# A change to a kernel

A Trainium2 kernel in Tile. Each change is traced through the code before it is run; then its result is given, and at the end why.

## The inputs

From the reference program:

~~~python
D_MODEL = 1024
BATCH = 1
SEQ = 256
DEPTH = 2
GRID_W = 64
CTX_LEN = 256
EPS = 1e-6
ROPE_BASE = 10000.0
Q_BLOCK = 128
F32 = jnp.float32
ML_HEADS = 4
ML_DH = 64
ML_W = ML_HEADS * ML_DH
ML_CHUNK = 128
ML_COLS = 4 * ML_W + 4 * ML_HEADS
MLA_HEADS = 4
MLA_Q_RANK = 192
MLA_KV_RANK = 128
MLA_NOPE = 64
MLA_ROPE = 32
MLA_V = 64
MLA_W = MLA_HEADS * MLA_V
MLA_COLS = MLA_Q_RANK + MLA_KV_RANK + MLA_ROPE
SW_HEADS = 4
SW_KV_HEADS = 2
SW_DH = 64
SW_WINDOW = 128
SW_BLOCK = 128
SW_W = SW_HEADS * SW_DH
SW_COLS = (SW_HEADS + 2 * SW_KV_HEADS) * SW_DH
LRU_W = 256
LRU_BLOCKS = 4
LRU_BW = LRU_W // LRU_BLOCKS
LRU_CONV = 4
LRU_C = 8.0
LRU_COLS = 2 * LRU_W
D_IN = ML_COLS + MLA_COLS + SW_COLS + LRU_COLS
D_MIX = ML_W + MLA_W + SW_W + LRU_W
COL_SPLITS = (ML_COLS, ML_COLS + MLA_COLS, ML_COLS + MLA_COLS + SW_COLS)
D_FF = 2816
N_EXPERTS = 8
TOP_K = 2
D_FF_EXPERT = 3584
kernel_name = 'hybrid_mlstm_mla_swa_rglru_moe_dit'
~~~

The reference program's inputs, by name, type and shape:

~~~text
x: float32 [1, 256, 1024]
c: float32 [1, 1024]
ctx: float32 [1, 256, 1024]
c_ctx: float32 [1024]
ada_w: float32 [2, 1024, 6144]
ada_b: float32 [2, 6144]
norm_mix: float32 [2, 1024]
norm_ffn: float32 [2, 1024]
w_in: float32 [2, 1024, 2416]
w_out: float32 [2, 1024, 1024]
ml_gate_b: float32 [2, 16]
ml_out_norm: float32 [2, 256]
mla_q_norm: float32 [2, 192]
mla_w_uq: float32 [2, 192, 384]
mla_kv_norm: float32 [2, 128]
mla_w_ukv: float32 [2, 128, 512]
mla_q_gain: float32 [2, 96]
mla_k_gain: float32 [2, 96]
sw_q_gain: float32 [2, 64]
sw_k_gain: float32 [2, 64]
sw_sink: float32 [2, 4]
lru_conv_w: float32 [2, 4, 256]
lru_conv_b: float32 [2, 256]
lru_wa: float32 [2, 2, 4, 64, 64]
lru_ba: float32 [2, 2, 256]
lru_wx: float32 [2, 2, 4, 64, 64]
lru_bx: float32 [2, 2, 256]
lru_lam: float32 [2, 2, 256]
ffn_w13: float32 [1, 1024, 5632]
ffn_w2: float32 [1, 2816, 1024]
moe_router: float32 [1, 1024, 8]
moe_router_b: float32 [1, 8]
moe_w13: float32 [1, 8, 1024, 7168]
moe_w2: float32 [1, 8, 3584, 1024]
~~~

## The kernel

This version passes the check below. Parts that the changes do not touch are left out, as marked.

~~~python
from contextlib import ExitStack, contextmanager
from itertools import chain
import numpy as np
import concourse.bass as bass
import concourse.tile as tile
from concourse import mybir
F32 = mybir.dt.float32
F32R = mybir.dt.float32r
I32 = mybir.dt.int32
AF = mybir.ActivationFunctionType
OP = mybir.AluOpType
AX = mybir.AxisListType
PSUM = bass.MemoryType.PSUM
D = 1024
KD = 8
NT = 512
CT, LT = slice(0, 256), slice(256, 512)
SEGS = (CT, LT)
EPS = 1e-6
D_FF = 2816
FE = 3584
NE = 8
FIRST = 0
SLOTS = {7: (128,), 0: (128, 32), 1: (128,), 2: (64,), 3: (64,), 4: (64,), 5: (64,), 6: (32,)}
BEYOND = ((0, 160, 128), (1, 128, 128), (2, 64, 128), (3, 64, 64), (4, 64, 64), (5, 64, 64), (6, 32, 64), (7, 128, 128))
CONST_COLS = {
# ... lines 27 to 31 left out
OFF, SPAN = {}, {}
# ... lines 33 to 39 left out
NCONST = _o
def shape_constants():
    c = np.zeros((128, NCONST), np.float32)
    def put(name, a):
        _, _, o, w = OFF[name]
        c[:a.shape[0], o:o + w] = a
# ... lines 46 to 55 left out
    def rope(dim):
        nf = dim // 4
        fr = (np.float32(10000.0) ** (-np.arange(nf, dtype=np.float32) / np.float32(nf))).astype(np.float32)
        cs = np.ones((4, 128, dim), np.float32)
        sn = np.zeros((4, 128, dim), np.float32)
        for h, q in enumerate((rows, cols)):
            a = q.astype(np.float32)[:, None] * fr[None, :]
            co, si = np.cos(a), np.sin(a)
            o = h * dim // 2
            cs[2:, :, o:o + dim // 2] = np.concatenate([co, co], 1).reshape(2, 128, -1)
            sn[2:, :, o:o + dim // 2] = np.concatenate([-si, si], 1).reshape(2, 128, -1)
        return [x.transpose(1, 0, 2).reshape(128, -1) for x in (cs, sn)]
# ... lines 68 to 71 left out
    put("fold", np.tile(np.eye(32), (4, 1)))
# ... lines 73 to 79 left out
    put("iota", np.tile(np.arange(320), (128, 1)))
    put("idx8", np.tile(np.arange(8), (128, 1)))
    put("rev8", np.tile(8 - np.arange(8), (128, 1)))
    put("tri8", np.tile((np.arange(8)[None, :] < np.arange(8)[:, None]).reshape(1, 64), (128, 1)))
    return c
def overlap(gens, n):
    live = []
    gens = list(gens)
    i = 0
    while gens or live:
        if gens and i % n == 0:
            live.append(gens.pop(0))
        i += 1
        for g in list(live):
            if next(g, live) is live:
                live.remove(g)
        yield
class Parts:
    def __init__(self, tiles, n):
        self.tiles, self.n = tiles, n
    def run(self, k, n):
        return self.tiles[k // self.n][:, k % self.n:k % self.n + n]
    def __getitem__(self, ix):
        _, k, *rest = ix
        return self.tiles[k // self.n][(slice(None), k % self.n, *rest)]
class Net:
    def __init__(self, tc, I, out, dbg=None, stage=99):
        self.tc, self.nc, self.I, self.out, self.dbg, self.stage = tc, tc.nc, I, out, dbg or {}, stage
        self.es = ExitStack()
        self.cp = self.es.enter_context(tc.tile_pool(name="const", bufs=1))
        self.cst = {}
        self.bg, self.aside = [], set()
        self.n = self.nload = self.phase = 0
        self.spare = None
    @contextmanager
    def psum(self, name, **tags):
        with self.tc.tile_pool(name=name, bufs=1, space=PSUM) as self.ps:
            self.banks = tags
            yield
    def dump(self, name, ap, rows=None):
        if name in self.dbg:
            dst = self.dbg[name]
            self.nc.sync.dma_start(dst, ap)
    def C(self, name):
        g, o, _, w = OFF[name]
        return self.cst[g][:, o:o + w]
    def load_consts(self, group, mk):
        a, b = SPAN[group]
        self.cst[group] = mk("c_" + group, (128, b - a))
        (self.nc.scalar if group == "base" else self.nc.sync).dma_start(self.cst[group], self.I["consts"][:, a:b])
    def bank(self, tag="A"):
        self.n += 1
        if tag not in self.banks:
            tag = next(iter(self.banks))
        return self.ps.tile([128, 512], F32, name=f"bank{tag}{self.n}", tag=tag, bufs=self.banks[tag])
    def load_w(self, shape, name, *parts):
        _, K, W = shape
        n = min(K, self.load // W)
        rs = []
        for k in range(0, K, n):
# ... lines 140 to 143 left out
            else:
                r = self.wp.tile([128, m, W], F32, name=name, tag="raw", bufs=self.nraw)
# ... lines 146 to 149 left out
    def split_w(self, raw, shape, name):
        _, K, W = shape
        n = min(K, self.piece // W)
        his, los = [], []
        with self.tc.high_priority(offset=self.ahead):
            for k in range(0, K, n):
                hi = self.wp.tile([128, n, W], F32R, name=name + "h", tag="whi", bufs=self.nhl)
                lo = self.wp.tile([128, n, W], F32R, name=name + "l", tag="wlo", bufs=self.nhl)
# ... lines 158 to 176 left out
    def weights(self, shape, name, src):
        with self.tc.high_priority(offset=self.ahead):
            r = self.load_w(shape, name, (slice(None), src))
        return self.split_w(r, shape, name)
    def setup(self):
        nc, cp, I = self.nc, self.cp, self.I
# ... lines 183 to 188 left out
        self.load_consts("base", lambda n, s: cp.tile(list(s), F32, name=n))
# ... lines 190 to 194 left out
        self.ident = self.C("ident")
        b = self.bank()
        nc.tensor.transpose(b[:, 0:16], p0, self.ident[0:16, 0:16])
        sl = self.sl = self.cp.tile([128, 16], F32, name="sl")
        self.stat = self.mp.tile([128, 8, 32], F32, name="stat")
# ... lines 200 to 208 left out
        self.pc1 = cp.tile([128, 128], F32, name="pc1")
# ... lines 210 to 212 left out
        self.mod = [cp.tile([128, 48, 2], F32, name=f"mod{l}") for l in range(2)]
        self.amod = {}
    def params(self):
        nc, cp, I = self.nc, self.cp, self.I
# ... lines 217 to 230 left out
        self.pc2 = cp.tile([128, 128], F32, name="pc2")
        self.rowp = cp.tile([128, 2, 196], F32, name="rowp")
# ... lines 233 to 244 left out
    def load_x(self):
        nc, cp = self.nc, self.cp
        xs = [cp.tile([128, 4, NT], F32, name=f"xT{k}") for k in range(2)]
        self.xT, self.dead = [xs[k // 4][:, k % 4] for k in range(KD)], xs[1]
        self.ssq = cp.tile([128, NT], F32, name="ssq")
# ... lines 250 to 255 left out
        self.tsq = cp.tile([128, 4], F32, name="tsq")
        part = cp.tile([128, 4, 2], F32, name="tsqp")
# ... lines 258 to 271 left out
        src = self.I["ada_w"][l, :, g * 1024:(g + 1) * 1024].rearrange("(k p) c -> p k c", p=128)
        rs, b = {}, None
        def own(eng):
            return self.tc.issue_after(self.anchor(eng)) if aside else ExitStack()
        def mark(ins):
            if aside:
                self.aside.add(ins.ins.name)
        def load(k):
            r = rs[k] = mk("adaw", (128, 1024))
            with own(nc.sync) if aside else self.tc.high_priority(offset=2000):
                mark(nc.sync.dma_start(r, src[:, k]))
# ... lines 283 to 317 left out
        src = self.I["ada_w"][l, :, n * 512:(n + 1) * 512].rearrange("(k p) c -> p k c", p=128)
# ... lines 319 to 333 left out
        for _ in range(lag):
# ... lines 335 to 343 left out
        for _ in range(lag):
# ... lines 345 to 360 left out
    def beside(self, gen, rate):
        self.bg.append([gen, rate if isinstance(rate, tuple) else (rate, rate), 0.0])
    def anchor(self, eng):
        for i in reversed(self.nc.cur_bb.bb.instructions):
            if i.engine == eng.engine and i.name not in self.aside:
                return i
    def tick(self, n=1.0):
        self.made = self.anchor(self.nc.vector)
        for q in list(self.bg):
            q[2] += q[1][self.phase] * n
            while q[2] >= 1:
                q[2] -= 1
                if next(q[0], self) is self:
                    self.bg.remove(q)
                    break
    def finish(self):
        for q in self.bg:
            for _ in q[0]:
                pass
        self.bg = []
    def scale_mod(self, l, which, ns=2, ks=slice(0, 8)):
        if (l, which) not in self.amod:
            self.amod[l, which] = self.cp.tile([128, 8, 2], F32, name=f"am{l}{which}")
        a = self.amod[l, which][:, ks, 0:ns]
        o, g = 8 + 24 * which, l * 64 + 8 * which
        g = self.pc1[:, g:g + 8][:, ks].unsqueeze(2).to_broadcast([128, ks.stop - ks.start, ns])
        self.nc.vector.scalar_tensor_tensor(a, self.mod[l][:, o:o + 8, 0:ns][:, ks], 1.0, g, op0=OP.add, op1=OP.mult)
# ... lines 388 to 403 left out
    def split_h(self, k, h, mk):
        nc = self.nc
        hi, lo = mk(f"hh{k}", F32R), mk(f"hl{k}", F32R)
        nc.scalar.activation(hi, h, AF.Copy)
        nc.vector.tensor_tensor(lo, h, hi.bitcast(F32), op=OP.subtract)
        self.hh.append(hi)
        self.hl.append(lo)
# ... lines 411 to 446 left out
        def modulated(u):
            self.scale_mod(0, 0, ks=slice(4 * u, 4 * u + 4))
            for k in range(4 * u, 4 * u + 4):
                for s in range(2):
                    v, a, b = xn[k][:, SEGS[s]], self.amod[0, 0][:, k, 1 - s:2 - s], self.mod[0][:, k, 1 - s:2 - s]
                    if s:
                        nc.scalar.activation(v, v, AF.Identity, scale=a, bias=b)
                    else:
                        nc.vector.tensor_scalar(v, v, a, b, op0=OP.mult, op1=OP.add)
                self.split_h(k, xn[k], mk)
        raw = lambda n, sh: self.T4(n, sh) if n == "adaw" else self.T2(n, shape=sh)
        scale, shift = (self.ada(0, g, raw, tag, 0, False) for g, tag in ((1, "C"), (0, "A")))
        for _ in range(8):
# ... lines 460 to 464 left out
        for _ in range(8):
            next(shift)
        for _ in chain(scale, shift):
# ... lines 468 to 471 left out
    def square_x(self, k, c0=0):
        nc = self.nc
        if k == 0:
            nc.scalar.activation(self.ssq[:, c0:], self.xT[k][:, c0:], AF.Square)
            return
        sq = self.wp.tile([128, NT], F32, name="sqx", tag="sqx", bufs=1)
        if k == 7:
            self.sq7 = sq
        for c in SEGS:
            if c.start >= c0:
                nc.scalar.activation(sq[:, c], self.xT[k][:, c], AF.Square)
        if k < 7:
            nc.vector.tensor_tensor(self.ssq[:, c0:], self.ssq[:, c0:], sq[:, c0:], op=OP.add)
    def mm3(self, out, whi, wlo, hhi, hlo, start, stop):
        t = self.nc.tensor
        t.matmul(out, lhsT=whi, rhs=hhi, start=start, stop=False)
        t.matmul(out, lhsT=whi, rhs=hlo, start=False, stop=False)
        t.matmul(out, lhsT=wlo, rhs=hhi, start=False, stop=stop)
    N4, N6 = 5, 4
    def T2(self, name, dt=F32, shape=(128, NT)):
        return self.mp.tile(list(shape), dt, name=name, tag="t2", bufs=self.N2)
    def T4(self, name, shape):
        return self.mp.tile(list(shape), F32, name=name, tag="t4", bufs=self.N4)
    def T6(self, name, shape):
        return self.mp.tile(list(shape), F32, name=name, tag="t6", bufs=self.N6)
    def win_unit(self, l, segs, name):
        W = sum(w for _, _, w in segs)
        with self.tc.high_priority(offset=self.ahead):
            r = self.load_w([128, 8, W], name,
                            *[(slice(o, o + w),
                               self.I["w_in"][l, :, c:c + w].rearrange("(k p) c -> p k c", p=128)) for o, c, w in segs])
        return self.split_w(r, [128, 8, W], name)
    def proj_T(self, w, a, b, c0=0):
        hi, lo = w
        bk = self.bank()
        for k in range(KD):
            self.mm3(bk[0:b - a, c0:], hi[:, k, a:b], lo[:, k, a:b], self.hh[k][:, c0:], self.hl[k][:, c0:],
                     k == 0, k == KD - 1)
        self.tick()
        return bk
    def proj_T2(self, w):
        hi, lo = w
        bs = [self.bank() for _ in range(2)]
        for k in range(KD):
            for c, b in enumerate(bs):
                s = slice(c * 128, c * 128 + 128)
                t, x, y = self.nc.tensor, self.hh[k], self.hl[k]
                t.matmul(b, lhsT=hi[:, k, s], rhs=x, start=(k == 0), stop=False)
                t.matmul(b, lhsT=lo[:, k, s], rhs=x, start=False, stop=False)
                t.matmul(b, lhsT=hi[:, k, s], rhs=y, start=False, stop=(k == KD - 1))
        self.tick(2)
        return bs
    def proj_N(self, w, t, W):
        hi, lo = w
        bk = self.bank()
        T = self.nc.tensor
        s = slice(t * 128, (t + 1) * 128)
        for k in range(KD):
            T.matmul(bk[:, :W], lhsT=self.hh[k][:, s], rhs=hi[:, k, :], start=(k == 0), stop=False)
            T.matmul(bk[:, :W], lhsT=self.hh[k][:, s], rhs=lo[:, k, :], start=False, stop=False)
            T.matmul(bk[:, :W], lhsT=self.hl[k][:, s], rhs=hi[:, k, :], start=False, stop=(k == KD - 1))
        self.tick(0.5)
        return bk
    def emit_y(self, i, y, c0):
        nc = self.nc
        hi, lo = (self.yp(f"y{p}{i}", F32R, (128, NT - c0)) for p in "hl")
        nc.scalar.activation(hi, y[:, c0:], AF.Copy)
        nc.vector.tensor_tensor(lo, y[:, c0:], hi.bitcast(F32), op=OP.subtract)
        self.yh[i], self.yl[i] = hi, lo
    def rstd(self, out, ss, dim):
        V = self.nc.vector
        n = ss.shape[-1]
        x, u = (self.mp.tile([128, n], F32, name=f"nw{i}", tag=f"nw{i}", bufs=2) for i in range(2))
        yi = self.mp.tile([128, n], I32, name="nwi", tag="nwi", bufs=2)
# ... lines 546 to 553 left out
    def tables(self, l):
        nc, mp = self.nc, self.mp
# ... lines 556 to 559 left out
        sw = mp.tile([128, 192], F32, name="gsw")
# ... lines 561 to 565 left out
        self.tab = mp.tile([128, 2, 4, 192], F32, name="tab")
# ... lines 567 to 570 left out
    def mlstm_gates(self, l, gs):
        nc, mp = self.nc, self.mp
# ... lines 573 to 579 left out
        V = nc.vector
# ... lines 581 to 584 left out
        one = self.C("ones")[0:32, 0:1]
        def scan(dst, d0, d1, init, op0, op1):
            V.tensor_tensor_scan(dst[0:32], d0(0, None), d1(0, None), init, op0=op0, op1=op1)
            r = dst[32:64]
            V.tensor_tensor_scan(r[:, CT][:, ::-1], d0(1, CT), d1(1, CT), init, op0=op0, op1=op1)
            V.tensor_tensor_scan(r[:, LT][:, ::-1], d0(1, LT), d1(1, LT), r[:, 0:1], op0=op0, op1=op1)
        def view(t):
            return lambda d, s: t[0:32] if d == 0 else t[32:64, s][:, ::-1]
# ... lines 593 to 602 left out
        self.acol = mp.tile([128, 4, 64], F32, name="acol")
        self.emcol = mp.tile([128, 4, 64], F32, name="emcol")
# ... lines 605 to 609 left out
    def mlstm_consts(self):
        nc, mp = self.nc, self.mp
        self.selr = mp.tile([64, 64], F32R, name="selr")
        self.identr = mp.tile([128, 128], F32R, name="identr")
        self.maskr = mp.tile([128, 2, 2, 128], F32R, name="maskr")
        with self.tc.issue_after(self.made):
            nc.vector.tensor_copy(self.selr, self.ident[0:64, 0:64])
            nc.vector.tensor_copy(self.identr, self.ident)
            for d in range(2):
                for i in range(2):
                    nc.vector.tensor_copy(self.maskr[:, d, i], self.C("mask_b" if d else "mask_f"))
    def mlstm(self, l, full):
        nc, mp = self.nc, self.mp
        V = nc.vector
# ... lines 624 to 639 left out
        def runs(d, s, ts):
            ts = list(ts)
            out = []
            for t in ts:
                if out and out[-1][1] == t:
                    out[-1][1] = t + 1
                else:
                    out.append([t, t + 1])
            return [(a, z, *place[d, s, a]) for a, z in out]
        def decays(h):
            E = Es[h] = [self.T2(f"E{i}") for i in range(len(rows))]
# ... lines 651 to 666 left out
        def products(h):
            E = Es[h]
            hp = slice(64 * (h % 2), 64 * (h % 2) + 64)
            for s in range(4):
                yield
                lo = max(t0, 2 * (s // 2)) * 128
                st = self.bank("B")
                nc.tensor.matmul(st[:, lo:], lhsT=self.kT[h // 2][hp, s * 128:(s + 1) * 128], rhs=self.qT[h // 2][hp, lo:],
                                 start=True, stop=True)
                for d in range(2):
                    for a, z, i, o in runs(d, s, see[d][s]):
                        e = E[i][:, o * 128:(o + z - a) * 128]
                        V.tensor_tensor(e, st[:, a * 128:z * 128], e, op=OP.mult)
        def values(h):
            E = Es[h]
            for d in range(2):
# ... lines 683 to 692 left out
                den = mp.tile([128, nt], F32, name="den", tag="den", bufs=4)
# ... lines 694 to 699 left out
                else:
                    tmp = mp.tile([128, nt, 64], F32, name="htmp", tag="htmp", bufs=2)
# ... lines 702 to 721 left out
        ss = mp.tile([128, nt * 4], F32, name="hss")
# ... lines 723 to 735 left out
    def items(self, i0, full, heads, sink=None):
        return [dict(i0=i0, h=h, head=hd, t=t, w=256 if t < 2 else 512, sink=sink, last=t == 3)
                for h, hd in enumerate(heads) for t in ((0, 1, 2, 3) if full else (2, 3))]
    def attend(self, items, full):
        nc, mp = self.nc, self.mp
        V = nc.vector
        c0 = 0 if full else 256
        obs = {}
        def scores(q):
# ... lines 745 to 753 left out
            nm = mp.tile([128, 4], F32, name="nm", tag="nm", bufs=8)
# ... lines 755 to 761 left out
            P = q["P"] = self.T2("P")
# ... lines 763 to 768 left out
        def turn(q, i):
            w = q["w"]
            b = self.bank("A")
            for s in range(0, w, 128):
                nc.tensor.transpose(b[:, s:s + 128], q["P"][:, s:s + 128], self.ident)
            pt = q["PT"] = self.T2("PT")
            if i % 2:
                nc.scalar.activation(pt[:, :w], b[:, :w], AF.Copy)
            else:
                V.tensor_copy(pt[:, :w], b[:, :w])
        def value(q):
            i0, h, t, w = q["i0"], q["h"], q["t"], q["w"]
            c, p = h // 2, 64 * (h % 2)
            if (i0, c) not in obs:
                obs[i0, c] = self.bank("B")
            ob = obs[i0, c]
            for s in range(w // 128):
                nc.tensor.matmul(ob[p:p + 64, t * 128:(t + 1) * 128], lhsT=q["head"][2](s), rhs=q["PT"][:, s * 128:(s + 1) * 128],
                                 start=(s == 0), stop=(s == w // 128 - 1))
            if q["last"] and p:
                self.emit_y(i0 + c, ob, c0)
        n = len(items)
        for i in range(n + 4):
# ... lines 792 to 797 left out
            yield
    def rope(self, dst, x, parts, t0, nf, tmp):
        nc = self.nc
        nt, nh, w = x.shape[1:]
        pr = lambda a: a.rearrange("p t h (a s f) -> p (t h a) s f", s=2, f=nf)
        nc.scalar.activation(pr(tmp), pr(x)[:, :, ::-1, :], AF.Copy)
        for a, z, o in parts:
            tb = lambda i: self.tab[:, i, t0:t0 + nt, o:o + w].unsqueeze(2).to_broadcast([128, nt, z - a, w])
            nc.gpsimd.tensor_tensor(tmp[:, :, a:z], tmp[:, :, a:z], tb(1), op=OP.mult)
            nc.vector.tensor_tensor(x[:, :, a:z], x[:, :, a:z], tb(0), op=OP.mult)
        nc.vector.tensor_tensor(dst, x, tmp, op=OP.add)
    def mla(self, l, full):
        nc, mp = self.nc, self.mp
        V = nc.vector
# ... lines 812 to 817 left out
        Q = self.T6("Q", (128, nq, 4, 96))
        K = self.T6("K", (128, 4, 4, 96))
# ... lines 820 to 835 left out
        kr = mp.tile([128, 4, 1, 32], F32, name="kr")
        V.tensor_copy(kr.rearrange("p t h c -> p (t h c)"), bk[:, 0:128])
        n1, n2 = 16, nq * 4
        ss = mp.tile([128, n1 + 2 * n2 + 4], F32, name="mss")
# ... lines 840 to 851 left out
        sq = mp.tile([128, 4, 32], F32, name="krsq")
# ... lines 853 to 857 left out
        def bc(a, z, w):
            return ss[:, a:z].unsqueeze(2).to_broadcast([128, z - a, w])
# ... lines 860 to 866 left out
        self.rope(kr, kr, ((0, 1, 160),), 0, 8, mp.tile([128, 4, 1, 32], F32, name="krt"))
        nc.gpsimd.tensor_copy(K[:, :, :, 64:96], kr.to_broadcast([128, 4, 4, 32]))
        yield
        gq = mp.tile([96, 1], F32, name="gq")
# ... lines 871 to 886 left out
    def swa(self, l, full):
        nc, mp = self.nc, self.mp
        V = nc.vector
        t0 = 0 if full else 2
        X = self.swx
        Xv = X.rearrange("p t h c -> p (t h) c")
        ss = mp.tile([128, 24], F32, name="xss")
# ... lines 894 to 898 left out
        V.tensor_tensor(Xv, Xv, ss.unsqueeze(2).to_broadcast([128, 24, 64]), op=OP.mult)
# ... lines 900 to 928 left out
    def lru_params(self, l):
        nc, mp = self.nc, self.mp
# ... lines 931 to 938 left out
        if l == 0:
            lam = self.pc2[:, 52:60]
            t = mp.tile([128, 8], F32, name="lamt")
            self.nsp = self.cp.tile([128, 2, 8], F32, name="nsp")
# ... lines 943 to 950 left out
    def lru_gates(self, l):
        nc, mp = self.nc, self.mp
        V = nc.vector
# ... lines 954 to 975 left out
    def lru_scan(self, l):
        nc, mp = self.nc, self.mp
        V = nc.vector
# ... lines 979 to 1005 left out
    def lru_out(self, full):
        nc = self.nc
        c0 = 0 if full else 256
        cs = slice(c0, NT)
        for c in range(2):
            h = self.hsc[c, 0]
            nc.vector.tensor_tensor(h[:, cs], self.gg[c][:, cs], h[:, cs], op=OP.mult)
    def mixer(self, l, full):
        nc, mp = self.nc, self.mp
        A = nc.scalar.activation
        V = nc.vector
# ... lines 1017 to 1019 left out
        T = self.T2
# ... lines 1021 to 1091 left out
        rs = self.mla_rs = mp.tile([128, 8], F32, name="mrs")
# ... lines 1093 to 1103 left out
        A(self.ckvg, b, AF.Copy, scale=self.pc2[:, 64 + l:65 + l])
# ... lines 1105 to 1142 left out
        for i, _ in enumerate(self.attend(self.todo[2] + self.todo[4], full)):
# ... lines 1144 to 1148 left out
        for _ in m:
            pass
    def w_out(self, l, full):
# ... lines 1152 to 1154 left out
        def part(u, k0, k1, start, stop):
            src = self.I["w_out"][l, k0 * 128:k1 * 128, u * 256:(u + 1) * 256]
            hi, lo = self.weights([128, k1 - k0, 256], "wo", src.rearrange("(k p) c -> p k c", p=128))
            for j in range(2):
# ... lines 1159 to 1161 left out
                for k in range(k0, k1):
                    s = slice(j * 128, j * 128 + 128)
                    self.mm3(bs[m][:, q0:], hi[:, k - k0, s], lo[:, k - k0, s], self.yh[k], self.yl[k],
                             start and k == k0, stop and k == k1 - 1)
                if start:
                    self.tick()
# ... lines 1168 to 1179 left out
    def ffn(self, l, fp):
        nc = self.nc
        w13, w2 = self.I["ffn_w13"][0], self.I["ffn_w2"][0]
        for f0, nf in ((0, 8), (8, 8), (16, 6)):
            uh, ul = [], []
            for p in range(nf // 2):
                c = (f0 + 2 * p) * 128
                bs = []
                for o, n in ((0, "wa"), (D_FF, "wg")):
                    hi, lo = self.weights([128, 8, 256], n, w13[:, o + c:o + c + 256].rearrange("(k p) c -> p k c", p=128))
                    if not bs and f0 + p == 0:
                        bs = self.proj_T2((hi, lo))
                        continue
                    for j in range(2):
                        s = slice(j * 128, j * 128 + 128)
                        b = self.bank()
                        for k in range(KD):
                            self.mm3(b, hi[:, k, s], lo[:, k, s], self.hh[k], self.hl[k], k == 0, k == KD - 1)
                        bs.append(b)
                        self.tick()
                for j in range(2):
                    sg = fp.tile([128, NT], F32, name="sg", tag="sg", bufs=2)
                    nc.scalar.activation(sg, bs[2 + j], AF.Silu)
                    u = fp.tile([128, NT], F32, name="u", tag="u", bufs=2)
                    nc.vector.tensor_tensor(u, bs[j], sg, op=OP.mult)
                    hi = fp.tile([128, NT], F32R, name="uh", tag="uT", bufs=18)
                    lo = fp.tile([128, NT], F32R, name="ul", tag="uT", bufs=18)
# ... lines 1207 to 1220 left out
                        c = SEGS[sg]
                        nc.vector.scalar_tensor_tensor(self.xT[m][:, c], b[:, c], self.mod[l][:, 40 + m, 1 - sg:2 - sg],
                                                       self.xT[m][:, c], op0=OP.mult, op1=OP.add)
                    if f0 == 16:
                        self.square_x(m)
                    self.tick(0.7)
    U2 = 22
    def S2(self, name, dt=F32, shape=(128, NT)):
        return self.mp.tile(list(shape), dt, name=name, tag="u2", bufs=self.U2)
    def sm(self, name, shape, dt=F32):
        return self.mp.tile(list(shape), dt, name=name)
    def router(self, mp):
        nc = self.nc
        mk = lambda n, sh, dt=F32: mp.tile(list(sh), dt, name=n)
        rt, self.rb, self.rw = mk("rt", (128, 8, 8)), mk("rb", (128, 8)), mk("rw", (128, 8, 16), F32R)
        s = self.I["moe_router_b"]
        nc.sync.dma_start(rt, self.I["moe_router"][0].rearrange("(k p) e -> p k e", p=128))
        nc.sync.dma_start(self.rb, bass.AP(tensor=s.tensor, offset=s.offset, ap=[[0, 128], [1, 8]]))
        self.load_consts("moe", mk)
        nc.scalar.activation(self.rw[:, :, 0:8], rt, AF.Copy)
        nc.vector.tensor_tensor(self.rw[:, :, 8:16], rt, self.rw[:, :, 0:8].bitcast(F32), op=OP.subtract)
    def route(self):
        nc = self.nc
        V = nc.vector
        lg = self.sm("lg", (128, 2, 8))
        rw, rb = self.rw, self.rb
        b = self.bank()
        for k in range(KD):
            nc.tensor.matmul(b[0:16, 0:256], lhsT=rw[:, k], rhs=self.hh[k], start=(k == 0), stop=False)
            nc.tensor.matmul(b[0:8, 0:256], lhsT=rw[:, k, 0:8], rhs=self.hl[k], start=False, stop=(k == KD - 1))
        lt = self.sm("lt", (16, 256))
        nc.scalar.activation(lt, b[0:16, 0:256], AF.Copy)
        b = self.bank()
        for t in range(2):
            nc.tensor.transpose(b[:, t * 16:t * 16 + 16], lt[:, t * 128:(t + 1) * 128], self.ident[0:16, 0:16])
        yield
        b8 = lambda a: a.unsqueeze(1).to_broadcast([128, 2, 8])
        c8 = lambda a: a.unsqueeze(2).to_broadcast([128, 2, 8])
        b = b[:, 0:32].rearrange("p (t i e) -> p t i e", i=2, e=8)
        V.tensor_tensor(lg, b[:, :, 0], b8(rb), op=OP.add)
# ... lines 1261 to 1265 left out
        for i in range(2):
            V.tensor_reduce(m[:, i], lg, axis=AX.X, op=OP.max)
            V.tensor_tensor(tm, lg, c8(m[:, i]), op=OP.is_equal)
            V.tensor_tensor(tm, tm, b8(rev), op=OP.mult)
            V.tensor_reduce(mx, tm, axis=AX.X, op=OP.max)
            V.tensor_tensor(oh[i], b8(rev), c8(mx), op=OP.is_equal)
            if i == 0:
                V.scalar_tensor_tensor(lg, oh[0], -3.0e38, lg, op0=OP.mult, op1=OP.add)
# ... lines 1274 to 1278 left out
        V.tensor_tensor(g[:, 1], g[:, 1], g[:, 0], op=OP.mult)
        inf = self.inf = self.sm("inf", (128, 3, 2, 8))
        V.tensor_tensor(inf[:, 0], oh[0], oh[1], op=OP.add)
        yield
        b = self.bank()
        ones = self.C("ones")
        mk = inf[:, 0]
        for t in range(2):
            nc.tensor.matmul(b[:, 0:8], lhsT=ones, rhs=mk[:, t], start=(t == 0), stop=(t == 1))
# ... lines 1288 to 1301 left out
        r1, r2 = self.sm("r1", (128, 8, 8)), self.sm("r2", (128, 8, 8))
        ce = key.unsqueeze(2).to_broadcast([128, 8, 8])
        cf = key.unsqueeze(1).to_broadcast([128, 8, 8])
        V.tensor_tensor(r1, cf, ce, op=OP.is_equal)
        V.tensor_tensor(r1, r1, self.C("tri8").rearrange("p (a b) -> p a b", b=8), op=OP.mult)
        V.tensor_tensor(r2, cf, ce, op=OP.is_gt)
# ... lines 1308 to 1311 left out
        ro = self.sm("ro", (128, 8, 8))
        V.tensor_tensor(ro, ix.unsqueeze(2).to_broadcast([128, 8, 8]), rank.unsqueeze(1).to_broadcast([128, 8, 8]),
                        op=OP.is_equal)
        pk = self.sm("pk", (128, 16))
        V.tensor_tensor(r1, ro, ix.unsqueeze(1).to_broadcast([128, 8, 8]), op=OP.mult)
        V.tensor_reduce(pk[:, 0:8], r1, axis=AX.X, op=OP.add)
        V.tensor_tensor(r1, ro, cnt.unsqueeze(1).to_broadcast([128, 8, 8]), op=OP.mult)
        V.tensor_reduce(pk[:, 8:16], r1, axis=AX.X, op=OP.add)
        for a, z, n in ((0, 1, 160.0), (1, 2, 128.0), (2, 6, 64.0), (6, 7, 32.0), (7, 8, 128.0)):
# ... lines 1321 to 1327 left out
        self.pi = pi
        self.inf = self.sm("infr", (128, 3, 2, 8))
        rr = self.sm("rr", (128, 2, 8, 8))
        for i in range(3):
            V.tensor_tensor(rr, inf[:, i].unsqueeze(2).to_broadcast([128, 2, 8, 8]),
                            ro.unsqueeze(1).to_broadcast([128, 2, 8, 8]), op=OP.mult)
            V.tensor_reduce(self.inf[:, i], rr, axis=AX.X, op=OP.add)
        yield
    def tokens(self):
        nc = self.nc
        self.ht = [[self.sm(f"ht{p}{t}", (128, D), F32R) for t in range(2)] for p in range(2)]
        for t in range(2):
            if t:
                yield
            c = slice(t * 128, t * 128 + 128)
            for p, src in enumerate((self.hh, self.hl)):
                for hf in range(2):
                    b = self.bank()
                    for k in range(4):
                        nc.tensor.transpose(b[:, k * 128:(k + 1) * 128], src[4 * hf + k][:, c].bitcast(F32), self.ident)
                    d = self.ht[p][t][:, hf * 512:(hf + 1) * 512]
                    nc.scalar.activation(d, b, AF.Copy)
        yield
        bs = []
        for t in range(2):
            c = slice(256 + t * 128, 384 + t * 128)
            for hf in range(2):
                b = self.bank()
                for k in range(4):
                    nc.tensor.transpose(b[:, k * 128:(k + 1) * 128], self.xT[4 * hf + k][:, c], self.ident)
                bs.append(b)
        self.acc = [self.xT[0:2], self.xT[2:4]]
        for i, b in enumerate(bs):
            nc.scalar.activation(self.acc[i // 2][i % 2], b, AF.Copy)
        yield
    def gather(self, blocks, col=None):
        nc = self.nc
        W = sum(n for _, _, n in blocks if n == 128)
        G = self.mp.tile([128, 2, 256], F32R, name="G", tag="G", bufs=1)
        o = 0
        res = []
        for r, base, n in blocks:
            q = r if col is None else col
            for t in range(2):
                nc.vector.tensor_scalar(G[:, t, o:o + n], self.C("iota")[:, base:base + n], self.inf[:, 1, t, q:q + 1],
                                        self.inf[:, 0, t, q:q + 1], op0=OP.is_equal, op1=OP.mult)
            gt = self.mp.tile([128, 256], F32R, name="GT", tag="GT", bufs=5)
            b = self.bank()
            for t in range(2):
                src = G[:, t, o:o + n].bitcast(F32)
                if n < 128:
                    g2 = self.mp.tile([128, 128 // n, n], F32, name="g2", tag="g2", bufs=2)
                    nc.vector.tensor_copy(g2, src.unsqueeze(1).to_broadcast([128, 128 // n, n]))
                    src = g2.rearrange("p a b -> p (a b)")
                nc.tensor.transpose(b[:, t * 128:(t + 1) * 128], src, self.ident)
            nc.scalar.activation(gt, b[:, 0:256], AF.Copy)
            if n < 128:
                x = self.mp.tile([128, 8, n], F32, name="xl", tag="xl", bufs=2)
                b = self.bank()
                for k in range(KD):
                    for i in range(2):
                        for t in range(2):
                            nc.tensor.matmul(b[:, n * k:n * k + n], lhsT=self.ht[i][t][:, k * 128:(k + 1) * 128], rhs=G[:, t, o:o + n],
                                             start=(i + t == 0), stop=(i + t == 2))
                nc.scalar.activation(x, b[:, 0:8 * n].rearrange("p (k s) -> p k s", k=KD), AF.Copy)
            else:
                x = self.mp.tile([128, 8, 2, 128], F32R, name="xe", tag="xe", bufs=1)
            res.append(dict(r=r, o=o, n=n, gt=gt, x=x))
            o += n
        for k in range(KD if W else 0):
            b = self.bank()
            bv = b.rearrange("p (i s) -> p i s", i=2)
            for i in range(2):
                for t in range(2):
                    nc.tensor.matmul(bv[:, i, 0:W], lhsT=self.ht[i][t][:, k * 128:(k + 1) * 128], rhs=G[:, t, 0:W],
                                     start=(t == 0), stop=(t == 1))
            for i, q in enumerate(q for q in res if q["n"] == 128):
                src, dst = bv[:, :, q["o"]:q["o"] + 128], q["x"][:, k]
                if (k + i) % 2:
                    nc.scalar.activation(dst, src, AF.Copy)
                else:
                    nc.vector.tensor_copy(dst, src)
        return res
    def which(self, r):
        return bass.ds(self.reg[r], 1) if r < NE - 1 else slice(FIRST, FIRST + 1)
    def products(self, bl, out, x, w, start, stop):
        t = self.nc.tensor
        n = bl["n"]
        if n == 128:
            hi, lo = w
            for j, b in enumerate(out):
                c = slice(512 * j, 512 * j + 512)
                t.matmul(b, lhsT=x[0], rhs=hi[:, c], start=start, stop=False)
                t.matmul(b, lhsT=x[0], rhs=lo[:, c], start=False, stop=False)
                t.matmul(b, lhsT=x[1], rhs=hi[:, c], start=False, stop=stop)
            return
        h = w.shape[-1] * n // 128
        for s in range(128 // n):
            t.matmul(out[0][n * s:n * s + n, 0:h], lhsT=x, rhs=w[:, s * h:(s + 1) * h], start=start, stop=stop)
    def tile_of(self, blocks, out, x, src, early, start, stop):
        _, K, W = src.shape
        if early is None:
            with self.tc.high_priority(offset=self.ahead):
                r = self.load_w([128, K, W], "w", (slice(None), src))
        else:
            r = early
        for bl in blocks:
            if bl["n"] < 128:
                for k in range(K):
                    self.products(bl, out[id(bl)], x(bl, k), r.tiles[0][:, k], start and k == 0, stop and k == K - 1)
        if any(bl["n"] == 128 for bl in blocks):
            hi, lo = self.split_w(r, [128, K, W], "w")
            for bl in blocks:
                if bl["n"] == 128:
                    for k in range(K):
                        self.products(bl, out[id(bl)], x(bl, k), (hi[:, k], lo[:, k]), start and k == 0, stop and k == K - 1)
    def turn(self, blocks, c, w):
        nc = self.nc
        for bl in blocks:
            n = bl["n"]
            for j, u in enumerate(bl.pop("t")):
                m = 4 if n == 128 else w * n // 128 // 128
                b = self.bank()
                for f in range(m):
                    nc.tensor.transpose(b[:, f * 128:(f + 1) * 128], u[:, f * 128:(f + 1) * 128], self.ident)
                bv = b[:, 0:128 * m].rearrange("p (f s) -> p f s", f=m)
                if n == 128:
                    hi, lo = self.S2("uh", F32R, (128, 4, 128)), self.S2("ul", F32R, (128, 4, 128))
                    nc.scalar.activation(hi, bv, AF.Copy)
                    nc.vector.tensor_tensor(lo, bv, hi.bitcast(F32), op=OP.subtract)
                    bl.setdefault("u", []).append((hi, lo))
                    continue
                if "u" not in bl:
                    bl["u"] = self.mp.tile([128, 28, n], F32, name=f"ut{n}", tag=f"ut{n}", bufs=64 // n)
                dst = bl["u"][:, c // 128:(c + w) // 128].rearrange("p (s f) x -> p s f x", f=m)
                nc.scalar.activation(dst, bv.rearrange("p f (s x) -> p s f x", x=n), AF.Copy)
    def expert(self, blocks, last=False):
        nc = self.nc
        V = nc.vector
        r = blocks[0]["r"]
        e = self.which(r)
        w13, w2 = self.I["moe_w13"][0][e], self.I["moe_w2"][0][e]
        channels = lambda a: a.rearrange("o (k p) c -> p (o k) c", p=128)
        todo = None
        i = 0
        for c in range(0, FE, 1024):
# ... lines 1474 to 1503 left out
            todo = c, w
        out = {id(bl): [self.bank() for _ in range(max(1, bl["n"] // 64))] for bl in blocks}
        def inner(f):
            def x(bl, k):
                if bl["n"] == 128:
                    hi, lo = bl["u"][(f + k) // 4]
                    return hi[:, (f + k) % 4], lo[:, (f + k) % 4]
                return bl["u"][:, f + k]
            return x
        for q in range(14):
            src = channels(w2[:, q * 256:(q + 1) * 256])
            if last and q == 13:
                for k in range(2):
                    self.tile_of(blocks, out, inner(2 * q + k), src[:, k:k + 1], None, False, k == 1)
            else:
                self.tile_of(blocks, out, inner(2 * q), src, None, q == 0, q == 13)
            if q == 0:
                self.turn(blocks, *todo)
            if q == 13:
                self.scale(blocks, out, last)
            yield
    def scale(self, blocks, out, last):
        nc = self.nc
        V = nc.vector
        for bl in blocks:
            n = bl["n"]
            h = min(512, 8 * n)
            for c, y in enumerate(out[id(bl)]):
                yg = self.S2("yg")
                if n == 128:
# ... lines 1534 to 1538 left out
                parts = (yg,)
                if not last:
                    parts = self.S2("yh", F32R), self.S2("yl", F32R)
                    nc.scalar.activation(parts[0][:, 0:h], yg[:, 0:h], AF.Copy)
# ... lines 1543 to 1545 left out
    def scatter(self):
        nc = self.nc
        for bl, parts, h, pieces in self.late:
            r = bl["r"]
            for p, c in pieces:
                for t in range(2):
                    b = self.bank()
                    for i, y in enumerate(parts):
                        g = bl["gt"][p, t * 128:(t + 1) * 128]
                        nc.tensor.matmul(b[:, 0:h], lhsT=g if len(parts) == 2 else g.bitcast(F32), rhs=y[p, 0:h], start=(i == 0),
                                         stop=(i == len(parts) - 1))
                    a = self.acc[t][c // 512][:, c % 512:c % 512 + h]
                    nc.vector.scalar_tensor_tensor(a, b[:, 0:h], self.inf[:, 2, t, r:r + 1], a, op0=OP.mult, op1=OP.add)
        self.late = []
    def blocks(self, r):
        return [(r, sum(SLOTS[r][:i]), n) for i, n in enumerate(SLOTS[r])]
    def lights(self, ranks, bl):
        for i, r in enumerate(ranks):
            nxt = None
            for j, _ in enumerate(self.expert(bl, i == len(ranks) - 1)):
                if j == 33 and i + 1 < len(ranks):
                    nxt = self.gather(self.blocks(ranks[i + 1]))
                yield
            bl = nxt
    def moe(self):
        nc = self.nc
        self.late = []
        route, tokens = self.route(), self.tokens()
        for g in (route, tokens, route, tokens, route):
            next(g)
        a = self.gather(self.blocks(7), FIRST)
        next(route)
        few = self.blocks(6)
        for j, _ in enumerate(self.expert(a)):
            if j == 4:
                next(tokens)
                self.spare = self.dead
            if j == 33:
                a = self.gather(self.blocks(0) + few)
                big, few = a[:-len(few)], a[-len(few):]
        light = self.lights((6, 5, 4, 3, 2), few)
        done = 0
        for r, total in ((0, 104), (1, 204)):
            start = done
            for j, _ in enumerate(self.expert(big)):
                if j == 33 and r == 0:
                    second = self.gather(self.blocks(1))
                while done < start + (total - start) * (j + 1) // 42:
                    next(light)
                    done += 1
            big = second
        self.scatter()
        for _ in light:
            pass
        more = nc.values_load(self.pi[0:1, 8:9], min_val=0, max_val=1,
                              skip_runtime_bounds_check_because="a comparison's result")
        self.scatter()
        self.store()
        with self.tc.If(more > 0):
            for b in BEYOND:
                for _ in self.expert(self.gather([b])):
                    pass
            self.scatter()
            self.store()
    def store(self):
        for c in range(2):
            for t in range(2):
                self.nc.sync.dma_start(self.out[t * 128:(t + 1) * 128, c * 512:(c + 1) * 512], self.acc[t][c])
    def halves(self):
        open_ = {}
        def mk(name, dt):
            kind = name.rstrip("01234567"), dt
            if kind in open_:
                return open_.pop(kind)[:, 256:512]
            t = self.S2(name, dt)
            open_[kind] = t
            return t[:, 0:256]
        return mk
    def elsewhere(self, i):
        ts = [self.S2("pre", F32, (128, 1, 512)) for _ in range(4)]
        o = (FE if i % 8 < 4 else 0) + i // 8 * 1024
        for q, t in enumerate(ts):
            k, c = i % 4 * 2 + q // 2, o + q % 2 * 512
            self.nc.sync.dma_start(t[:, 0], self.I["moe_w13"][0][FIRST, k * 128:(k + 1) * 128, c:c + 512])
        return ts
    def ffn_h(self, fp):
        return lambda n, dt: fp.tile([128, NT], dt, name=n, tag="t2", bufs=21)
    def run(self):
        tc, nc = self.tc, self.nc
        pool = tc.tile_pool
        self.nraw, self.nhl, self.load, self.piece, self.ahead = 3, 4, 1024, 512, 800
        right = dict(bufs=1, side="right")
        with pool(name="weights", **right) as self.wp:
            with pool(name="mix0", bufs=1) as self.mp, self.psum("pmix0", A=4, B=3, C=1):
# ... lines 1640 to 1642 left out
                self.g2row = self.cp.tile([128, D], F32, name="g2row")
                self.first_h(self.T2)
                with self.tc.issue_after(self.anchor(nc.sync)):
                    nc.sync.dma_start(self.g2row, bass.AP(tensor=s.tensor, offset=s.offset + 6 * D + 5 * D, ap=[[0, 128], [1, D]]))
                def mk(nm, sh):
                    return self.mp.tile(list(sh), F32, name=nm, tag=nm, bufs={"adaw": 4, "adar": 1}[nm])
# ... lines 1649 to 1655 left out
            with pool(name="ffn0", bufs=1) as fp, pool(name="ffn0s", bufs=1) as self.mp, self.psum("pffn", A=7, C=1):
                self.make_h(0, 1, self.ffn_h(fp))
                mk = lambda nm, sh=(128, NT): fp.tile(list(sh), F32, name=nm, tag=nm,
# ... lines 1659 to 1664 left out
            with pool(name="y1", **right) as yp, self.psum("pmix1", A=4, B=4):
                with pool(name="mix1", bufs=1) as self.mp:
                    self.N2, self.yp = 33, lambda n, dt, sh: yp.tile(list(sh), dt, name=n)
# ... lines 1668 to 1679 left out
def kernel(**inputs):
# ... lines 1681 to 1685 left out
    I = {k: nc.dram_tensor(f"in_{k}_dram", a.shape, mybir.dt.from_np(a.dtype), kind="ExternalInput").ap()
         for k, a in arrays.items()}
    out = nc.dram_tensor("out_0_dram", (256, D), F32, kind="ExternalOutput").ap()
# ... lines 1689 to 1693 left out
~~~

## The check

Each version is built for the chip and then run in the instruction-level simulator with its race detector on. The run must end, and the outputs must be finite and agree with the reference within bounds. A version can fail by a data race, a semaphore race, a deadlock, NaN or inf, wrong values, a read of memory that it has not written, or a refusal by the build. The simulator fills memory that was never written with NaN and refuses most reads of bytes that still belong to an earlier tile. Tile gives a tile its slot at its first write; tiles of one tag take their slots in the order in which the code first writes them, while other ready work may be reordered; a deadlock over slots is found when the kernel is built.

## Change 1, to the kernel above

~~~diff
--- before.py
+++ after.py
@@ -1361,53 +1361,56 @@
             nc.scalar.activation(self.acc[i // 2][i % 2], b, AF.Copy)
         yield
     def gather(self, blocks, col=None):
-        nc = self.nc
-        W = sum(n for _, _, n in blocks if n == 128)
-        G = self.mp.tile([128, 2, 256], F32R, name="G", tag="G", bufs=1)
+        res = []
+        for _ in self.gathering(blocks, res, col):
+            pass
+        return res
+    def gathering(self, blocks, res, col=None):
+        nc = self.nc
+        high = lambda: self.tc.high_priority(offset=600)
+        W = sum(n for _, _, n in blocks)
         o = 0
-        res = []
-        for r, base, n in blocks:
-            q = r if col is None else col
-            for t in range(2):
-                nc.vector.tensor_scalar(G[:, t, o:o + n], self.C("iota")[:, base:base + n], self.inf[:, 1, t, q:q + 1],
-                                        self.inf[:, 0, t, q:q + 1], op0=OP.is_equal, op1=OP.mult)
-            gt = self.mp.tile([128, 256], F32R, name="GT", tag="GT", bufs=5)
-            b = self.bank()
-            for t in range(2):
-                src = G[:, t, o:o + n].bitcast(F32)
-                if n < 128:
-                    g2 = self.mp.tile([128, 128 // n, n], F32, name="g2", tag="g2", bufs=2)
-                    nc.vector.tensor_copy(g2, src.unsqueeze(1).to_broadcast([128, 128 // n, n]))
-                    src = g2.rearrange("p a b -> p (a b)")
-                nc.tensor.transpose(b[:, t * 128:(t + 1) * 128], src, self.ident)
-            nc.scalar.activation(gt, b[:, 0:256], AF.Copy)
-            if n < 128:
-                x = self.mp.tile([128, 8, n], F32, name="xl", tag="xl", bufs=2)
+        with high():
+            G = self.mp.tile([128, 2, 256], F32R, name="G", tag="G", bufs=1)
+            for r, base, n in blocks:
+                q = r if col is None else col
+                for t in range(2):
+                    nc.vector.tensor_scalar(G[:, t, o:o + n], self.C("iota")[:, base:base + n], self.inf[:, 1, t, q:q + 1],
+                                            self.inf[:, 0, t, q:q + 1], op0=OP.is_equal, op1=OP.mult)
+                gt = self.mp.tile([128, 256], F32R, name="GT", tag="GT", bufs=5)
                 b = self.bank()
-                for k in range(KD):
-                    for i in range(2):
-                        for t in range(2):
-                            nc.tensor.matmul(b[:, n * k:n * k + n], lhsT=self.ht[i][t][:, k * 128:(k + 1) * 128], rhs=G[:, t, o:o + n],
-                                             start=(i + t == 0), stop=(i + t == 2))
-                nc.scalar.activation(x, b[:, 0:8 * n].rearrange("p (k s) -> p k s", k=KD), AF.Copy)
-            else:
-                x = self.mp.tile([128, 8, 2, 128], F32R, name="xe", tag="xe", bufs=1)
-            res.append(dict(r=r, o=o, n=n, gt=gt, x=x))
-            o += n
-        for k in range(KD if W else 0):
-            b = self.bank()
-            bv = b.rearrange("p (i s) -> p i s", i=2)
-            for i in range(2):
                 for t in range(2):
-                    nc.tensor.matmul(bv[:, i, 0:W], lhsT=self.ht[i][t][:, k * 128:(k + 1) * 128], rhs=G[:, t, 0:W],
-                                     start=(t == 0), stop=(t == 1))
-            for i, q in enumerate(q for q in res if q["n"] == 128):
-                src, dst = bv[:, :, q["o"]:q["o"] + 128], q["x"][:, k]
-                if (k + i) % 2:
-                    nc.scalar.activation(dst, src, AF.Copy)
-                else:
-                    nc.vector.tensor_copy(dst, src)
-        return res
+                    src = G[:, t, o:o + n].bitcast(F32)
+                    if n < 128:
+                        g2 = self.mp.tile([128, 128 // n, n], F32, name="g2", tag="g2", bufs=2)
+                        nc.vector.tensor_copy(g2, src.unsqueeze(1).to_broadcast([128, 128 // n, n]))
+                        src = g2.rearrange("p a b -> p (a b)")
+                    nc.tensor.transpose(b[:, t * 128:(t + 1) * 128], src, self.ident)
+                nc.scalar.activation(gt, b[:, 0:256], AF.Copy)
+                x = self.mp.tile([128, 8, n], F32, name="xl", tag="xl", bufs=2) if n < 128 else \
+                    self.mp.tile([128, 8, 2, 128], F32R, name="xe", tag="xe", bufs=1)
+                res.append(dict(r=r, o=o, n=n, gt=gt, x=x))
+                o += n
+        yield
+        for k in range(KD):
+            with high():
+                b = self.bank()
+                bv = b.rearrange("p (i s) -> p i s", i=2)
+                for i in range(2):
+                    for t in range(2):
+                        nc.tensor.matmul(bv[:, i, 0:W], lhsT=self.ht[i][t][:, k * 128:(k + 1) * 128], rhs=G[:, t, 0:W],
+                                         start=(t == 0), stop=(t == 1))
+                for i, q in enumerate(res):
+                    src, dst = bv[:, :, q["o"]:q["o"] + q["n"]], q["x"][:, k]
+                    if q["n"] < 128:
+                        nc.scalar.activation(dst, src[:, 0], AF.Copy)
+                        nc.vector.tensor_tensor(dst, dst, src[:, 1], op=OP.add)
+                    elif k % 2:
+                        nc.scalar.activation(dst, src, AF.Copy)
+                    else:
+                        nc.vector.tensor_copy(dst, src)
+            if k % 2 and k < KD - 1:
+                yield
     def which(self, r):
         return bass.ds(self.reg[r], 1) if r < NE - 1 else slice(FIRST, FIRST + 1)
     def products(self, bl, out, x, w, start, stop):
@@ -1563,9 +1566,14 @@
         for i, r in enumerate(ranks):
             nxt = None
             for j, _ in enumerate(self.expert(bl, i == len(ranks) - 1)):
-                if j == 33 and i + 1 < len(ranks):
-                    nxt = self.gather(self.blocks(ranks[i + 1]))
+                if j == 29 and i + 1 < len(ranks):
+                    nxt = []
+                    g = self.gathering(self.blocks(ranks[i + 1]), nxt)
+                if j >= 29 and j % 2 and nxt is not None:
+                    next(g, None)
                 yield
+            for _ in g if nxt else ():
+                pass
             bl = nxt
     def moe(self):
         nc = self.nc
@@ -1580,16 +1588,22 @@
             if j == 4:
                 next(tokens)
                 self.spare = self.dead
-            if j == 33:
-                a = self.gather(self.blocks(0) + few)
-                big, few = a[:-len(few)], a[-len(few):]
+            if j == 29:
+                a = []
+                g = self.gathering(self.blocks(0) + few, a)
+            if j >= 29 and j % 2:
+                next(g, None)
+        big, few = a[:-len(few)], a[-len(few):]
         light = self.lights((6, 5, 4, 3, 2), few)
         done = 0
         for r, total in ((0, 104), (1, 204)):
             start = done
             for j, _ in enumerate(self.expert(big)):
-                if j == 33 and r == 0:
-                    second = self.gather(self.blocks(1))
+                if j == 29 and r == 0:
+                    second = []
+                    g = self.gathering(self.blocks(1), second)
+                if j >= 29 and j % 2 and r == 0:
+                    next(g, None)
                 while done < start + (total - start) * (j + 1) // 42:
                     next(light)
                     done += 1
~~~

### Trace

1. The hunks in order, without judgement.
 - Hunk 1: `gather` becomes a wrapper that drains a new generator `gathering(blocks, res, col)`. `W` now sums all `n`, not only those of 128. Selector writes to `G` (tag "G", bufs=1, [128, 2, 256]), `gt` (tag "GT", bufs=5), `g2` (bufs=2), a bank for the transposes, and `xl` (bufs=2) or `xe` (bufs=1) sit in one stage ending in `yield`. The `k` loop runs two trips per stage, one bank per `k`, and small blocks are filled by an activation and an add instead of by eight groups in one bank.
 - Hunk 2: `lights` opens the next gathering at `j == 29`, steps it at each odd `j >= 29`, and drains it after the expert.
 - Hunk 3: `moe` opens and steps its gatherings in the same way for expert 7 and for the rank 0 expert, without the drain after the expert; `big, few` are cut after the loop.

2. Shapes. `SLOTS` gives 128 for rank 7, 128+32 for rank 0, and 32 for rank 6. `self.blocks(0) + few` gives W = 128+32+32 = 192. `bv` is the 512-column bank split as i=2, s=256, so 192 fits, and `G` has 256 columns. Rank 1 gives W=128, ranks 2 to 5 give 64, and each BEYOND entry gives 128 or 64. All fit.

3. Does the second group in a bank spoil the first? `bv[:, 0, 0:W]` runs t=0 with start and t=1 with stop, then `bv[:, 1, 0:W]` starts. By the Trainium skill's PSUM page a start clears the has_written bits, not the data, and group i=0 has no matmul left at that point. Its numbers stand.

4. Small-block values. `nc.scalar.activation(dst, src[:, 0], AF.Copy)` writes `xl[:, k]` [128, n]; then `tensor_tensor(dst, dst, src[:, 1], op=OP.add)` takes one SBUF and one PSUM input. The PSUM page allows a VectorE instruction one tensor input from PSUM. Sum of the hi part and the lo part, which equals the earlier accumulation up to rounding. `dst` is written before it is read, and the dependency is tracked.

5. Count of stages. The yields are one after setup, then after k=1, 3, 5. So five `next` calls finish it: setup, k0-1, k2-3, k4-5, k6-7. Odd `j` from 29 to 41 offers seven calls: 29, 31, 33, 35, 37 are used, and the rest return None through the default. Is the expert 42 yields long? The first half of `expert` is left out, but the printed part yields 14 times, `(j + 1) // 42` scales to it, and `elsewhere` indexes with `i // 8` and `i % 4`, which gives 28 steps for 3584 channels. So 28 + 14 = 42, and j=28 is q=0.

6. Expert 7. At j=29 `a = []` rebinds the name while the running generator holds the old list. Stages fall at j=29..37 and no light is running. `a[:-len(few)]` uses the tuple list of length 1, so `few` becomes the rank 6 entry. All w13 products reading the old `xe` were emitted by j=27, so the single `xe` slot frees. `for _ in g if nxt else ()` in `lights` parses as a conditional; for the last rank `nxt` is None and the tuple is empty. No fault here.

7. Do two gatherings ever run at once? Each light's call number n (1-based) maps to local j = (n-1) % 42. Its gathering stages lie at local j 29, 31, 33, 35, 37. First light (rank 6): n = 30..38. Second light (rank 5): n-1 = 71, so n = 72 for the setup, through n = 80.
 The rank 0 loop advances lights to `104 * (j + 1) // 42`:
 - j=0: 2. j=11: 29. j=12: 32, so n=30 is made here; j=15: 39. The first light's gathering lies within j=12..15, while the rank 0 loop has no open gathering.
 - j=28: 104*29//42 = 71.
 - j=29: 104*30//42 = 74.
 - j=31: 79. j=33: 84. j=35: 89. j=36: 91.
 At j=29 the body first runs `next(g, None)` for blocks(1), which is setup A. Then the while loop makes n=72, 73, 74. n=72 is local j=29 of rank 5, which makes `self.gathering(self.blocks(4), nxt)` and runs its setup B. A's first matmuls reading `G` (k=0, 1) come only at big j=31. The two overlap.

8. What does the overlap do to slot "G"? A wrote `G` at j=29. Its readers are the two transposes already emitted, and the matmuls with `rhs=G[:, t, 0:W]` for k=0..7, emitted at big j=31, 33, 35, 37. B's `nc.vector.tensor_scalar(G[:, t, o:o + n], ...)` is the first write of the next tile of tag "G", bufs=1. It needs A's tile released, which needs A's k=7 matmuls.

9. Can the scheduler get out by running A's matmuls ahead of B's write? A's k=0 writes `b = self.bank()`. B's setup also took `b = self.bank()` for `nc.tensor.transpose(b[...], src, self.ident)`, earlier in code order. Both calls use the default tag, so both get the same PSUM tag whatever the left-out `psum` line for this phase gives. Tiles of one tag are first written in code order, so A's k=0 bank cannot be first written before B's transpose bank. B's transpose reads `g2`, a copy of B's `G` (n=64 for rank 4). The circle is:
 - B's `G` write waits for A's k=7 matmul.
 - A's k=0 to k=7 banks wait behind B's transpose bank.
 - B's transpose bank waits for B's `g2`, which waits for B's `G` write.
 More banks under the tag do not help, because the order, not the number, binds. `high_priority` changes only rank among ready work.

10. Does a boundary shift rescue it? A is open for light calls 72 through 91, since the k=6, 7 stage runs at j=37 before lights go past 91. B's setup at n=72 sits on the first call of that window. A's setup comes before it in the same trip. Had B opened first, its `G` would be held until n=80 and A's setup would block the same way, so either order closes the circle.

11. The rank 1 loop: `r == 0` is false there, so only the light gatherings run, one at a time. BEYOND calls the draining `gather`, which is atomic. No second collision is needed.

12. Weighing. Shapes, PSUM groups, operand legality and stage counts hold. The only fault found is the overlap of the blocks(1) gathering with the blocks(4) gathering on the single `G` slot, tied by bank order. It depends on no timing, so the forecast is that the build finds a deadlock over slots before anything runs.

Verdict before the run: it deadlocks (chance of passing: 4 in 100).

### Result

The version deadlocked.

~~~text
DeadlockException: Deadlock detected!
Tile G_12203 (needed by I-12204, InstTensorScalarPtr from kernel.py::1378) is waiting for a slot of tag 'G' (without tag= or offset=, a tile's tag is its name) of pool 'moe' (bufs=1); all of that tag's slots are held by G_12188.
If the tiles on a line above must be live at the same time, raise bufs= for their tag or give some of them another tag.
  line 1703, in kernel: with tile.TileContext(nc) as tc:
~~~

## Trying a fix

Steps 7 to 9 found this fault: the waiting G_12203 is rank 4's selector, written at line 1378, and the holder G_12188 is rank 1's, under bufs=1. Rank 4's gathering ends at call 80, big j=32, so opening rank 1's at j=33 separates them without more SBUF.

~~~diff
--- before.py
+++ after.py
@@ -1600,8 +1600,8 @@
             start = done
             for j, _ in enumerate(self.expert(big)):
-                if j == 29 and r == 0:
+                if j == 33 and r == 0:
                     second = []
                     g = self.gathering(self.blocks(1), second)
-                if j >= 29 and j % 2 and r == 0:
+                if j >= 33 and j % 2 and r == 0:
                     next(g, None)
                 while done < start + (total - start) * (j + 1) // 42:
~~~

Calls 72 to 80 fall in big j=29 to 32, since 104*33//42 = 81. Rank 1's five stages then take j=33, 35, 37, 39 and 41 exactly, and the next light gathering starts at call 114, in the rank 1 loop. No tile is added. The open risk is another circle, over GT's five slots, whose scatter calls inside expert are left out, or over banks. The order of GT writes matches the passing kernel's, so passing is likely. Chance of passing: 87 in 100.

The patched version passed the check.

The pass confirms that two open gatherings caused the deadlock, and the patch cures it; the patched version was not run on a chip. Rank 1's gathering keeps its five stages but starts at j=33, where the old `gather` stood, so it gives up the earlier start and the overlap with rank 4's. The separation rests on the totals `(0, 104), (1, 204)` and on `expert` yielding 42 times, which lines left out decide; the last stage now falls on j=41, so one yield fewer would leave k=6 and 7 of rank 1 unmade. A second buffer for `G` would be another place to mend, at the cost of SBUF.

## Why change 1 failed

The rule that decides the case is one of the stated Tile rules: tiles of one tag are first written in the order in which the code writes them. A later gathering's transpose bank therefore comes before the banks that the open one still needs. Before the change, `gather` emitted every reader of `G` before returning, so no other gathering could come between the writes of a selector and its last use.

On a chip. The build stops while the instructions are being ordered, so no program exists and nothing reaches a chip.

The trace in hindsight. The forecast was right. Step 7 decided it by counting `light` calls against `104 * (j + 1) // 42`, which puts call 72 inside rank 0's trip j=29. Steps 8 and 9 then tied the single `G` slot to the bank order. Recounted, 71, 74, 79, 84, 89 and 91 all hold, as do the widths 192, 128 and 64.

Step 5's count of 42 yields and step 6's claim about j=27 rest on left-out lines of `expert`. The message confirms the tag, the one slot and the `InstTensorScalarPtr` that waits. It does not name the ranks, which come from step 7's count, or the bank edge of step 9, which follows from the printed `bank` and the rule on first writes. Step 10 moved only the order in which the two gatherings open; the patched version moves rank 1's past the end of rank 4's, and its pass agrees with the count.

To carry over. When a helper that ran to its end becomes a generator stepped from interleaved loops, count the calls to see whether two instances are open at once, and compare that with the `bufs` of each tile held across a yield and with the order of the other tags both use.
